# A change to a kernel

A Trainium2 kernel in Tile. Each change is traced through the code before it is run; then its result is given, and at the end why.

## The inputs

From the reference program:

~~~python
D_MODEL = 1024
BATCH = 1
SEQ = 256
DEPTH = 2
N_MIXERS = 2
N_CONV = (DEPTH + 1) // 2
N_ATTN = DEPTH // 2
CONV_WIDTH = 31
N_HEADS = 8
HEAD_DIM = D_MODEL // (2 * N_HEADS)
V_DIM = 2 * HEAD_DIM
Q_BLOCK = 128
NUM_BUCKETS = 32
MAX_EXACT = NUM_BUCKETS // 2
MAX_DISTANCE = 128
D_FF = int(math.ceil(8 * D_MODEL / 3 / 256) * 256)
PLE_DIM = 256
EPS = 1e-6
DEPTH_2 = 1
CHUNK = 64
SGU_BLOCK = 128
D_A = 1024
A_GROUPS = 8
A_GROUP_DIM = D_A // A_GROUPS
D_B = 1024
POOL_WINDOWS = (2, 4, 8, 16)
B_GROUPS = len(POOL_WINDOWS)
B_GROUP_DIM = D_B // B_GROUPS
D_C = 1024
CONV_WIDTH_2 = 3
N_BRANCH = 3
SPLIT_SIZES = (D_A, D_A, D_A, D_B, D_B, D_C, D_C, D_C, D_C, N_BRANCH * D_MODEL)
N_IN = sum(SPLIT_SIZES)
SPLIT_OFFSETS = tuple(int(o) for o in np.cumsum(SPLIT_SIZES)[:-1])
RMS_EPS = 1e-6
LN_EPS = 1e-5
_drawn_inputs = setup_inputs
def setup_inputs(seed=0):
    out = dict(first_inputs(seed))
    for name, value in second_inputs(seed + 1).items():
        if name != "x":
            out[name + "_2"] = value
    return out
def setup_inputs(seed=0):
    import zlib
    import numpy as np
    out = dict(_drawn_inputs(seed))
    spreads = {}
    factors = {'conv_b_pw1': 3.064,
     'conv_ln_b': 3.394,
     'attn_q_norm_g': 2.681,
     'attn_k_norm_g': 2.743,
     'attn_lambda_k2': 4.135,
     'ple_norm_g': 5.14,
     'sgu_ln_g_2': 8.0,
     'sgu_ln_b_2': 48.807,
     'sgu_b_2': 8.0,
     'pool_b_2': 8.0,
     'pool_scale_2': 3.62,
     'conv_b_2': 50.073,
     'attn_lambda_k1': 2.856}
    for name, (base, spread) in spreads.items():
        noise = np.random.default_rng([zlib.crc32(name.encode()), seed]).standard_normal(out[name].shape)
        drawn = base * np.exp(spread * noise) if base else spread * noise
        out[name] = __import__('jax').numpy.asarray(drawn.astype(out[name].dtype))
    for name, factor in factors.items():
        out[name] = (out[name] * factor).astype(out[name].dtype)
    return out
~~~

## The kernel

This version passes the check below.

~~~python
import math
from contextlib import ExitStack
import numpy as np
import concourse.bass as bass
import concourse.tile as tile
from concourse import mybir
from concourse._compat import with_exitstack
from concourse.masks import make_identity
F32 = mybir.dt.float32
F32R = mybir.dt.float32r
AF = mybir.ActivationFunctionType
ALU = mybir.AluOpType
AX = mybir.AxisListType
P = 128
D = 1024
S = 256
NT = S // P
KD = D // P
DFF = 2816
KF = DFF // P
TAPS = 31
HEADS = 8
HD = 64
NB = 32
EPS = 1e-6
LN_EPS = 1e-5
NEG = -1.0e30
LAMBDA_INIT = 0.8 - 0.6 * math.exp(-0.3 * 1)
WINDOWS = (2, 4, 8, 16)
RW = 384
CONV_DVE = (0, 2, 6, 7)
CONV_POOL = (1, 3)
CONV_PE = (4, 5)
LOOKAHEAD = 4
LEAD = 4
WARM = 16
FILL = 4
WAIT_RES = (9, 14)
WAIT_PLE = (14, 23)
def t5_buckets(dist):
    n = np.maximum(dist, 0)
    nf = np.maximum(n, 1).astype(np.float32)
    large = 16 + (
        np.log(nf / np.float32(16)) / np.float32(math.log(128 / 16)) * np.float32(16)
    ).astype(np.int32)
    return np.where(n < 16, n, np.minimum(large, NB - 1))
def shape_constants():
    i = np.arange(RW)
    dist = 255 - i
    hot = np.zeros((NB + 1, RW), np.float32)
    ok = dist >= 0
    hot[t5_buckets(dist)[ok], i[ok]] = 1.0
    hot[NB, ~ok] = 1.0
    s = np.arange(S)
    band = np.zeros((P, 4, 384), np.float32)
    for k, w in enumerate(WINDOWS):
        m = ((s[None, :] <= s[:, None]) & (s[None, :] > s[:, None] - w)).astype(np.float32)
        m /= np.minimum(s + 1, w).astype(np.float32)[:, None]
        m -= np.eye(S, dtype=np.float32)
        band[:, k, :S] = m[:, :P].T
        band[:, k, S:] = m[P:, P:].T
    return hot, band.reshape(P, 4 * 384)
@with_exitstack
def model_kernel(ctx: ExitStack, tc: tile.TileContext, I: dict, hot, band, out):
    nc = tc.nc
    PS = bass.MemoryType.PSUM
    def pool(name, bufs=1, **kw):
        return ctx.enter_context(tc.tile_pool(name=name, bufs=bufs, **kw))
    const = pool("const")
    p_raw = pool("raw", 4)
    p_hi = pool("whi", 8)
    p_lo = pool("wlo", 8)
    p_act = pool("act")
    p_bc = pool("bc", 2)
    p_t4 = pool("t4", 6)
    p_t2 = pool("t2", 4)
    p_sm = pool("sm", 4)
    p_acc = pool("acc", 2, space=PS)
    p_pt = pool("pt", 4, space=PS)
    p_dram = pool("dram", 1, space=bass.MemoryType.DRAM)
    n_tiles = [0]
    def nm(s):
        n_tiles[0] += 1
        return f"{s}_{n_tiles[0]}"
    def t4(shape=(P, D), dt=F32):
        return p_t4.tile(list(shape), dt, tag="t4", name=nm("t4"))
    def t2(shape=(P, 512), dt=F32):
        return p_t2.tile(list(shape), dt, tag="t2", name=nm("t2"))
    def sm(n, dt=F32):
        return p_sm.tile([P, n], dt, tag=f"sm{n}", name=nm("sm"))
    def acc():
        return p_acc.tile([P, D], F32, tag="acc", name=nm("acc"))
    def ptile():
        return p_pt.tile([P, 512], F32, tag="pt", name=nm("pt"))
    zero = const.tile([P, P], F32, name="zero")
    nc.vector.memset(zero, 0.0)
    pt = ptile()
    for _ in range(WARM):
        nc.tensor.matmul(pt[:, :P], zero, zero, start=True, stop=True)
    sig = sm(1)
    nc.scalar.activation(sig, zero[:, :1], AF.Sigmoid)
    ident = const.tile([P, P], F32, name="ident")
    make_identity(nc, ident)
    mhalf = const.tile([P, 16], F32, name="mhalf")
    nc.gpsimd.memset(mhalf, -0.5)
    def bc(src):
        t = p_bc.tile([P, D], F32, tag="bc", name=nm("bc"))
        nc.sync.dma_start(t, src.partition_broadcast(P))
        return t
    def split(dst_hi, dst_lo, src):
        nc.scalar.activation(dst_hi, src, AF.Copy)
        nc.vector.tensor_tensor(out=dst_lo, in0=src, in1=dst_hi.bitcast(F32), op=ALU.subtract)
    def split_scaled(dst_hi, dst_lo, src, f):
        nc.scalar.activation(dst_hi, src, AF.Copy, scale=f)
        nc.vector.scalar_tensor_tensor(out=dst_lo, in0=src, scalar=f, in1=dst_hi.bitcast(F32), op0=ALU.mult, op1=ALU.subtract)
    stream = []
    units = {}
    n_sub = [0]
    def add_unit(key, parts, width=1024):
        stream.append((key, parts, width))
    made = [0]
    rounding = {}
    def make_next():
        key, parts, width = stream[made[0]]
        made[0] += 1
        raw = p_raw.tile([P, 1024], F32, tag="raw", name=nm("raw"))
        for dst, src in parts:
            nc.sync.dma_start(dst(raw), src)
        hi = p_hi.tile([P, 1024], F32R, tag="whi", name=nm("whi"))
        lo = p_lo.tile([P, 1024], F32R, tag="wlo", name=nm("wlo"))
        rounding[key] = nc.scalar.activation(hi[:, :width], raw[:, :width], AF.Copy).ins
        for c in range(0, width, 512):
            s = slice(c, min(width, c + 512))
            eng = nc.gpsimd if n_sub[0] % 5 in (1, 3) else nc.vector
            n_sub[0] += 1
            eng.tensor_tensor(out=lo[:, s], in0=raw[:, s], in1=hi[:, s].bitcast(F32), op=ALU.subtract)
        units[key] = (hi, lo)
    order = {}
    def need(key):
        if not order:
            order.update((u[0], i) for i, u in enumerate(stream))
        while made[0] < min(len(stream), order[key] + 1 + LOOKAHEAD):
            make_next()
        return units[key]
    def add_full(key, w, nk=KD):
        for u in range(nk):
            add_unit((key, u), [(lambda raw: raw, w[u * P:(u + 1) * P, :])])
    def add_pair(key, wa, wb, c, n, kper):
        for u in range(KD // kper):
            add_unit((key, u), [
                (
                    lambda raw, h=h: raw.rearrange("p (k h n) -> p k h n", k=kper, h=2)[:, :, h, :],
                    w[u * kper * P:(u + 1) * kper * P, c:c + n].rearrange("(k p) n -> p k n", p=P),
                )
                for h, w in enumerate((wa, wb))
            ])
    w1 = I["conv_w_pw1"][0]
    for g in range(4):
        add_pair(("pw1", g), w1[:, :D], w1[:, D:], g * 256, 256, 2)
    add_full("pp0", I["ple_w_proj"][0], 2)
    add_full("pw2", I["conv_w_pw2"][0])
    def add_ffn(i):
        wg, wu = I["ffn_w_gate"][i], I["ffn_w_up"][i]
        for g in range(5):
            add_pair((f"gu{i}", g), wg, wu, g * 512, 512, 1)
        add_pair((f"gu{i}", 5), wg, wu, 2560, 256, 2)
        add_full(f"down{i}", I["ffn_w_down"][i], KF)
        add_full(f"ple{i}", I["ple_w_gate"][i])
    add_ffn(0)
    wqkv = I["attn_w_qkv"][0]
    for c in range(2):
        add_pair(("qk", c), wqkv[:, :D], wqkv[:, D:2 * D], c * 512, 512, 1)
    add_full("v", wqkv[:, 2 * D:])
    add_full("pp1", I["ple_w_proj"][1], 2)
    add_full("wo", I["attn_w_o"][0])
    add_ffn(1)
    win = I["w_in_2"][0]
    def add_win(j):
        add_full(("in", j), win[:, j * D:(j + 1) * D])
    for j in (1, 0, 2, 3, 4):
        add_win(j)
    for c in range(2):
        add_unit(("band", c), [(lambda raw: raw[:, :768], band[:, c * 768:(c + 1) * 768])], 768)
    add_win(5)
    for k in range(2):
        add_unit(("poolw", k), [(
            lambda raw: raw.rearrange("p (g n) -> p g n", g=4),
            I["pool_w_2"][0][:, k * P:(k + 1) * P, :].rearrange("g p n -> p g n"),
        )])
    for j in (7, 8, 6, 9):
        add_win(j)
    add_full("bra", I["w_branch_a_2"][0])
    add_win(10)
    add_full("brb", I["w_branch_b_2"][0])
    add_win(11)
    add_full("brc", I["w_branch_c_2"][0])
    add_full("wout", I["w_out_2"][0])
    count = [0]
    pending = []
    pin = [False]
    def mm(out, lhsT, rhs, **kw):
        i = nc.tensor.matmul(out, lhsT, rhs, **kw)
        if pin[0]:
            tc.keep_in_program_order(i)
            pin[0] = False
        count[0] += 1
        while pending and pending[0][0] <= count[0]:
            run_pending()
    def run_pending():
        pending.pop(0)[2](True)
        pin[0] = True
    def put_off(n, t, f):
        pending.append((count[0] + n, t, f))
        pending.sort(key=lambda x: x[0])
    def before(t):
        while any(p[1] == t for p in pending):
            run_pending()
    def mm3(accs, lh, ll, wh, wl, start, stop):
        n = len(accs)
        for b in range(n):
            mm(accs[b], lh, wh[b], start=start, stop=False)
        for b in range(n):
            mm(accs[b], lh, wl[b], start=False, stop=False)
        for b in range(n):
            mm(accs[b], ll, wh[b], start=False, stop=stop)
    def stage(keys, lhs, done, kper=1, nb=2, lead=LEAD):
        accs = [acc(), acc()]
        n = len(keys)
        nk = n * kper
        cuts = list(range(n, 0, -lead))[::-1]
        lo_u = 0
        for cut in cuts:
            us = range(lo_u, cut)
            lo_u = cut
            for t in range(NT):
                before(t)
                for u in us:
                    wh, wl = (w.rearrange("p (k b n) -> p k b n", k=kper, b=nb) for w in need(keys[u]))
                    for k in range(kper):
                        kt = u * kper + k
                        lh, ll = lhs(t, kt)
                        mm3(
                            [accs[t][:, b * 512:(b + 1) * 512] for b in range(nb)], lh, ll,
                            [wh[:, k, b] for b in range(nb)], [wl[:, k, b] for b in range(nb)],
                            kt == 0, kt == nk - 1,
                        )
                if cut == n:
                    done(t, accs[t])
    uth = p_act.tile([P, KD, S], F32R, name="uth")
    utl = p_act.tile([P, KD, S], F32R, name="utl")
    def ut(t, kt):
        return uth[:, kt, t * P:(t + 1) * P], utl[:, kt, t * P:(t + 1) * P]
    def transposed(src, n, dst, pinned=False):
        for b0 in range(0, n, 4):
            m = min(4, n - b0)
            pt = ptile()
            for b in range(m):
                i = nc.tensor.transpose(pt[:, b * P:(b + 1) * P], src[:, (b0 + b) * P:(b0 + b + 1) * P], ident)
                if pinned:
                    tc.keep_in_program_order(i)
            dst(b0, m, pt[:, :m * P].rearrange("p (b n) -> p b n", b=m))
    def into(hi, lo, t, k0=0):
        def put(b0, m, pt):
            s = (slice(None), slice(k0 + b0, k0 + b0 + m), slice(t * P, (t + 1) * P))
            split(hi[s], lo[s], pt)
        return put
    def rstd_of(ssq, n, scale, eps, post=None):
        r = sm(n)
        nc.gpsimd.tensor_scalar(out=r, in0=ssq, scalar1=scale, scalar2=eps, op0=ALU.mult, op1=ALU.add)
        r2 = sm(n)
        nc.gpsimd.tensor_tensor(out=r2, in0=r, in1=mhalf[:, :n], op=ALU.pow)
        if post is not None:
            nc.gpsimd.tensor_scalar(out=r2, in0=r2, scalar1=post, scalar2=0.0, op0=ALU.mult, op1=ALU.add)
        return r2
    def norm_stat(x):
        junk = t4()
        ssq = sm(1)
        nc.scalar.activation(junk, x, AF.Square, accum_out=ssq)
        return rstd_of(ssq, 1, 1.0 / D, EPS)
    rstd = [None, None]
    def norm_ut(t, g, update, wait):
        for c in range(2):
            s = slice(c * 512, (c + 1) * 512)
            update(s)
            u = t2()
            nc.vector.tensor_tensor(out=u, in0=h[t][:, s], in1=g[:, s], op=ALU.mult)
            put_off(wait[c], t, lambda pinned, u=u, c=c: transposed(u, 4, into(uth, utl, t, 4 * c), pinned))
        rstd[t] = norm_stat(h[t])
    h = []
    for t in range(NT):
        ht = p_act.tile([P, D], F32, name=f"h{t}")
        nc.sync.dma_start(ht, I["x"][0, t * P:(t + 1) * P, :])
        h.append(ht)
    g_conv = bc(I["conv_norm_g"][0])
    at = {}
    prt = const.tile([P, 96], F32, name="prt")
    def blocks(v):
        return v.rearrange("(j c) -> j c", c=P)
    def params(base, items):
        prow = t4((P, P))
        r0 = 0
        for name, src in items:
            n = src.shape[0]
            if src.shape[1] == HD:
                for c in range(2):
                    nc.sync.dma_start(prow[r0:r0 + n, c * HD:(c + 1) * HD], src)
            else:
                nc.sync.dma_start(prow[r0:r0 + n, :], src)
            at[name] = base + r0
            r0 += n
        pt = ptile()
        nc.tensor.transpose(pt[:, :r0], prow[:r0, :], ident[:r0, :r0])
        nc.vector.tensor_copy(prt[:, base:base + r0], pt[:, :r0])
        return base + r0
    def pcol(name, j=0):
        return prt[:, at[name] + j:at[name] + j + 1]
    base = params(0, [("b1", blocks(I["conv_b_pw1"][0])), ("dwb", blocks(I["conv_dw_b"][0]))])
    dww = t4((124, 2, P))
    nc.sync.dma_start(dww, I["conv_dw_w"][0].rearrange("k (j c) -> (k j) c", c=P).rearrange("(a r) c -> r a c", a=2))
    wdw = const.tile([P, 2, 124], F32, name="wdw")
    pt = ptile()
    for a in range(2):
        nc.tensor.transpose(pt[:, a * 124:(a + 1) * 124], dww[:, a, :], ident[:124, :124])
    nc.vector.tensor_copy(wdw, pt[:, :248].rearrange("p (a r) -> p a r", a=2))
    wdwf = wdw.rearrange("p a r -> p (a r)")
    rs = [norm_stat(h[t]) for t in range(NT)]
    for c in range(2):
        for t in range(NT):
            s = slice(c * 512, (c + 1) * 512)
            u = t2()
            nc.vector.scalar_tensor_tensor(
                out=u, in0=h[t][:, s], scalar=rs[t], in1=g_conv[:, s], op0=ALU.mult, op1=ALU.mult
            )
            transposed(u, 4, into(uth, utl, t, 4 * c))
    cbuf = p_act.tile([P, 2, KD, 288], F32, tag="bigA", name="cbuf")
    ubuf, cout = cbuf[:, 0], cbuf[:, 1]
    nc.gpsimd.memset(ubuf[:, :, 0:30], 0.0)
    def tap(k, j):
        return wdwf[:, k * KD + j:k * KD + j + 1]
    n_fill = [0]
    def filler():
        u = 3 + n_fill[0] // FILL
        n_fill[0] += 1
        return tc.issue_after(rounding[("pw1", min(u, 15) // 4), min(u, 15) % 4])
    def conv_dve(j, s0=0, n=S):
        o = cout[:, j, s0:s0 + n]
        for k in range(TAPS):
            src = ubuf[:, j, s0 + k:s0 + k + n]
            if k == 0:
                nc.vector.tensor_scalar(out=o, in0=src, scalar1=tap(k, j), scalar2=pcol("dwb", j), op0=ALU.mult, op1=ALU.add)
            else:
                nc.vector.scalar_tensor_tensor(out=o, in0=src, scalar=tap(k, j), in1=o, op0=ALU.mult, op1=ALU.add)
            yield
    prods = p_act.tile([P, 6, 4, S], F32, tag="bigB", name="prods")
    def conv_pool(j):
        tot = None
        for i, k0 in enumerate(range(0, TAPS, 4)):
            n = min(4, TAPS - k0)
            pr = prods[:, 3 * CONV_POOL.index(j) + (1 + i % 2 if i else 0)]
            for k in range(n):
                kw = dict(bias=pcol("dwb", j)) if k0 + k == 0 else {}
                with filler():
                    nc.scalar.activation(
                        pr[:, k, :], ubuf[:, j, k0 + k:k0 + k + S], AF.Identity if kw else AF.Copy, scale=tap(k0 + k, j), **kw
                    )
            if tot is None:
                tot = pr
            else:
                for k in range(0, n, 2):
                    s = slice(k, min(n, k + 2))
                    nc.gpsimd.tensor_tensor(out=tot[:, s, :], in0=tot[:, s, :], in1=pr[:, s, :], op=ALU.add)
        nc.gpsimd.tensor_tensor(out=tot[:, :2, :], in0=tot[:, :2, :], in1=tot[:, 2:, :], op=ALU.add)
        nc.gpsimd.tensor_tensor(out=cout[:, j, :S], in0=tot[:, 0, :], in1=tot[:, 1, :], op=ALU.add)
    def diags(j):
        out = []
        for k0 in range(0, TAPS, 8):
            n = min(8, TAPS - k0)
            dg = t4((P, 8, P))
            if j % 2:
                w = wdwf.rearrange("p (k j) -> p k j", j=KD)[:, k0:k0 + n, j]
                nc.gpsimd.tensor_tensor(
                    out=dg[:, :n, :], in0=ident.unsqueeze(1).to_broadcast([P, n, P]),
                    in1=w.unsqueeze(2).to_broadcast([P, n, P]), op=ALU.mult,
                )
            else:
                for k in range(n):
                    with filler():
                        nc.scalar.activation(dg[:, k, :], ident, AF.Copy, scale=tap(k0 + k, j))
            out += [dg[:, k, :] for k in range(n)]
        return out
    def conv_pe(j):
        cp = ptile()
        for k, dg in enumerate(diags(j)):
            last = nc.tensor.matmul(cp[:, :S], dg, ubuf[:, j, k:k + S], start=k == 0, stop=k == TAPS - 1)
        nc.scalar.activation(cout[:, j, :S], cp[:, :S], AF.Identity, bias=pcol("dwb", j))
        return last.ins
    def run(*gens):
        gens = list(gens)
        while gens:
            gens = [g for g in gens if next(g, 0) is None]
    for g in range(4):
        outs = []
        if g == 0:
            for jj in range(2):
                a = acc()
                outs += [(jj, half, a[:, half * 512:half * 512 + S]) for half in range(2)]
        else:
            for jj in range(2):
                a = ptile()
                outs += [(jj, half, a[:, half * S:(half + 1) * S]) for half in range(2)]
        for kts, os in [(range(2 * u, 2 * u + 2), outs) for u in range(4)] if g == 0 else [(range(KD), [o]) for o in outs]:
            for jj, half, o in os:
                c = half * 256 + jj * P
                for kt in kts:
                    wh, wl = (w[:, (kt % 2) * 512 + c:(kt % 2) * 512 + c + P] for w in need((("pw1", g), kt // 2)))
                    nc.tensor.matmul(o, wh, uth[:, kt, :], start=kt == 0, stop=False)
                    nc.tensor.matmul(o, wh, utl[:, kt, :], start=False, stop=False)
                    nc.tensor.matmul(o, wl, uth[:, kt, :], start=False, stop=kt == KD - 1)
        for jj in range(2):
            j = 2 * g + jj
            (_, _, ua), (_, _, ug) = outs[2 * jj:2 * jj + 2]
            sg = t2((P, S))
            nc.scalar.activation(sg, ug, AF.Sigmoid, bias=pcol("b1", KD + j))
            nc.vector.scalar_tensor_tensor(
                out=ubuf[:, j, 30:30 + S], in0=ua, scalar=pcol("b1", j), in1=sg, op0=ALU.add, op1=ALU.mult
            )
    for j in CONV_PE:
        last_conv = conv_pe(j)
    for j in CONV_POOL:
        conv_pool(j)
    for a, b in zip(CONV_DVE[::2], CONV_DVE[1::2]):
        run(conv_dve(a), conv_dve(b))
    if len(CONV_DVE) % 2:
        run(conv_dve(CONV_DVE[-1]))
    def ple_proj(i):
        pth = t2((P, 2, S), F32R)
        ptl = t2((P, 2, S), F32R)
        for t in range(NT):
            px = t2((P, 256))
            nc.sync.dma_start(px, I["p"][i, 0, t * P:(t + 1) * P, :])
            transposed(px, 2, into(pth, ptl, t))
        w = [need((f"pp{i}", k)) for k in range(2)]
        dst = p_act.tile([P, NT, D], F32, tag="m8", name=f"pproj{i}")
        for t in range(NT):
            for b in range(2):
                pt = ptile()
                s = slice(b * 512, (b + 1) * 512)
                for k in range(2):
                    ts = slice(t * P, (t + 1) * P)
                    mm3([pt], pth[:, k, ts], ptl[:, k, ts], [w[k][0][:, s]], [w[k][1][:, s]], k == 0, k == 1)
                nc.scalar.activation(dst[:, t, s], pt, AF.Copy)
        return dst
    pproj = ple_proj(0)
    g_ln = bc(I["conv_ln_g"][0])
    b_ln = bc(I["conv_ln_b"][0])
    for t in range(NT):
        a = acc()
        st = p_sm.tile([P, 2, 6], F32, tag="bn", name=nm("bn"))
        for c in range(2):
            for j in range(4 * c, 4 * c + 4):
                with tc.issue_after(last_conv):
                    nc.tensor.transpose(a[:, j * P:(j + 1) * P], cout[:, j, t * P:(t + 1) * P], ident)
            nc.vector.bn_stats(out=st[:, c, :], in_=a[:, c * 512:(c + 1) * 512])
        mv = sm(2)
        nc.vector.bn_aggr(out=mv, in_=st)
        r = rstd_of(mv[:, 1:2], 1, 1.0, EPS)
        for c in range(2):
            s = slice(c * 512, (c + 1) * 512)
            xn = t2()
            nc.vector.scalar_tensor_tensor(
                out=xn, in0=a[:, s], scalar=mv[:, 0:1], in1=g_ln[:, s], op0=ALU.subtract, op1=ALU.mult
            )
            nc.vector.scalar_tensor_tensor(out=xn, in0=xn, scalar=r, in1=b_ln[:, s], op0=ALU.mult, op1=ALU.add)
            def put(b0, m, pt, t=t, c=c):
                y = t2((P, m, P))
                nc.scalar.activation(y, pt, AF.Silu)
                s = (slice(None), slice(4 * c, 4 * c + 4), slice(t * P, (t + 1) * P))
                split(uth[s], utl[s], y)
            transposed(xn, 4, put)
    params(base, [
        ("cw", I["conv_w_2"][0].rearrange("k (j c) -> (k j) c", c=P)), ("cb", blocks(I["conv_b_2"][0])),
        ("sb", I["sgu_b_2"][0]), ("qg", I["attn_q_norm_g"]), ("kg", I["attn_k_norm_g"]), ("sg", I["attn_sub_norm_g"]),
    ])
    def residual(g):
        def done(t, a):
            norm_ut(t, g, lambda s: nc.vector.tensor_tensor(out=h[t][:, s], in0=a[:, s], in1=h[t][:, s], op=ALU.add), WAIT_RES)
        return done
    b_pw2 = bc(I["conv_b_pw2"][0])
    for t in range(NT):
        nc.gpsimd.tensor_tensor(out=h[t], in0=h[t], in1=b_pw2, op=ALU.add)
    g = bc(I["ffn_norm_g"][0])
    stage([("pw2", u) for u in range(KD)], ut, residual(g))
    def ffn(i):
        ath = p_act.tile([P, KF, S], F32R, tag="bigA", name=nm("ath"))
        atl = p_act.tile([P, KF, S], F32R, tag="bigB", name=nm("atl"))
        rs = list(rstd)
        for g in range(6):
            n = 512 if g < 5 else 256
            def done(t, acc, n=n, g=g):
                sg = t2((P, n))
                nc.scalar.activation(sg, acc[:, :n], AF.Silu, scale=rs[t])
                a = t2((P, n))
                nc.vector.scalar_tensor_tensor(out=a, in0=acc[:, n:2 * n], scalar=rs[t], in1=sg, op0=ALU.mult, op1=ALU.mult)
                transposed(a, n // P, into(ath, atl, t, 4 * g))
            if g < 5:
                stage([((f"gu{i}", g), u) for u in range(KD)], ut, done)
            else:
                stage([((f"gu{i}", g), u) for u in range(KD // 2)], ut, done, kper=2, nb=1, lead=LEAD // 2)
        gg = bc(I["ple_norm_g"][i])
        def at_(t, kt):
            return ath[:, kt, t * P:(t + 1) * P], atl[:, kt, t * P:(t + 1) * P]
        stage([(f"down{i}", u) for u in range(KF)], at_, residual(gg))
    def ple(i, pproj, g):
        rs = list(rstd)
        def done(t, acc):
            sg = t4()
            def update(s):
                nc.scalar.activation(sg[:, s], acc[:, s], AF.Sigmoid, scale=rs[t])
                nc.vector.tensor_tensor(out=sg[:, s], in0=sg[:, s], in1=pproj[:, t, s], op=ALU.mult)
                nc.vector.tensor_tensor(out=h[t][:, s], in0=h[t][:, s], in1=sg[:, s], op=ALU.add)
            norm_ut(t, g, update, WAIT_PLE)
        stage([(f"ple{i}", u) for u in range(KD)], ut, done)
    ffn(0)
    g = bc(I["attn_norm_g"][0])
    ple(0, pproj, g)
    lam_in = t2((P, 4, HD))
    for n, src in enumerate(("attn_lambda_q1", "attn_lambda_k1", "attn_lambda_q2", "attn_lambda_k2")):
        nc.gpsimd.dma_start(lam_in[:, n, :], I[src][0].partition_broadcast(P))
    lp = t2((P, 2, HD))
    for c in range(2):
        nc.vector.tensor_tensor(out=lp[:, c, :], in0=lam_in[:, 2 * c, :], in1=lam_in[:, 2 * c + 1, :], op=ALU.mult)
    ls = sm(2)
    nc.vector.tensor_reduce(out=ls, in_=lp, op=ALU.add, axis=AX.X)
    le = sm(2)
    nc.scalar.activation(le, ls, AF.Exp)
    lam = const.tile([P, 1], F32, name="lam")
    nc.vector.scalar_tensor_tensor(out=lam, in0=le[:, 0:1], scalar=LAMBDA_INIT, in1=le[:, 1:2], op0=ALU.add, op1=ALU.subtract)
    subg = const.tile([P, 1], F32, name="subg")
    nc.vector.tensor_scalar(out=subg, in0=pcol("sg"), scalar1=1.0 - LAMBDA_INIT, scalar2=None, op0=ALU.mult)
    hot_sb = t2((NB + 1, RW))
    nc.gpsimd.dma_start(hot_sb, hot)
    rb = const.tile([NB + 1, HEADS], F32, name="rb")
    nc.gpsimd.memset(rb[NB:NB + 1, :], NEG)
    nc.gpsimd.dma_start(rb[:NB, :], I["rel_bias"])
    pt = ptile()
    nc.tensor.matmul(pt[:HEADS, :RW], rb, hot_sb, start=True, stop=True)
    rsb = t2((HEADS, RW))
    nc.vector.tensor_copy(rsb, pt[:HEADS, :RW])
    rd = p_dram.tile([HEADS, RW], F32, name="rd")
    nc.sync.dma_start(rd, rsb)
    skew = p_dram.tile([HEADS, P * (RW + 1)], F32, name="skew")
    nc.sync.dma_start(
        skew.rearrange("h (q i) -> q h i", i=RW + 1)[:, :, :RW], rd.unsqueeze(0).to_broadcast([P, HEADS, RW])
    )
    bias = p_act.tile([P, HEADS, S], F32, tag="m8", name="bias")
    nc.sync.dma_start(bias, skew[:, P - 1:P - 1 + P * RW].rearrange("h (q k) -> q h k", k=RW)[:, :, :S])
    ah = p_act.tile([P, 3, D, 2], F32R, tag="bigA", name="attn_hi")
    al = p_act.tile([P, 3, D, 2], F32R, tag="bigB", name="attn_lo")
    ahf = ah.rearrange("p a d t -> p a (d t)")
    alf = al.rearrange("p a d t -> p a (d t)")
    qkT = [(ahf[:, n].rearrange("p (h s) -> p h s", h=HEADS), alf[:, n].rearrange("p (h s) -> p h s", h=HEADS)) for n in range(2)]
    v_h, v_l = (x[:, 2].rearrange("p (t d) -> p t d", t=NT) for x in (ahf, alf))
    def project_qk(c):
        def done(t, acc):
            for n in range(2):
                s = slice(n * 512, (n + 1) * 512)
                gcol = pcol("qg" if n == 0 else "kg")
                x = t2()
                nc.scalar.activation(x, acc[:, s], AF.Copy, scale=rstd[t])
                sq = t2()
                nc.scalar.activation(sq, acc[:, s], AF.Square, scale=rstd[t])
                ss = sm(8)
                nc.vector.tensor_reduce(out=ss, in_=sq.rearrange("p (g d) -> p g d", d=HD), op=ALU.add, axis=AX.X)
                r = rstd_of(ss, 8, 1.0 / HD, EPS, HD ** -0.5 if n == 0 else None)
                nc.vector.tensor_tensor(
                    out=x.rearrange("p (g d) -> p g d", d=HD), in0=x.rearrange("p (g d) -> p g d", d=HD),
                    in1=r.unsqueeze(2).to_broadcast([P, 8, HD]), op=ALU.mult,
                )
                def put(b0, m, pt, t=t, n=n, c=c, gcol=gcol):
                    s = (slice(None), slice(4 * c, 4 * c + 4), slice(t * P, (t + 1) * P))
                    split_scaled(qkT[n][0][s], qkT[n][1][s], pt, gcol)
                transposed(x, 4, put)
        stage([(("qk", c), u) for u in range(KD)], ut, done)
    def softmax(t, h0, nh):
        nk = P * (t + 1)
        s = t4((P, 2, nh, nk))
        mx = p_sm.tile([P, 2, nh], F32, tag="mx", name=nm("mx"))
        nmx = p_sm.tile([P, 2, nh], F32, tag="nmx", name=nm("nmx"))
        sums = p_sm.tile([P, 2, nh], F32, tag="sums", name=nm("sums"))
        for c in range(2):
            lg = ptile().rearrange("p (h k) -> p h k", h=nh)
            r = slice(c * HD, (c + 1) * HD)
            qs = slice(t * P, (t + 1) * P)
            for hh in range(nh):
                (qh, ql), (kh, kl) = ((a[r, h0 + hh, :], b[r, h0 + hh, :]) for a, b in qkT)
                o = lg[:, hh, :]
                nc.tensor.matmul(o, qh[:, qs], kh[:, :nk], start=True, stop=False)
                nc.tensor.matmul(o, qh[:, qs], kl[:, :nk], start=False, stop=False)
                nc.tensor.matmul(o, ql[:, qs], kh[:, :nk], start=False, stop=True)
            nc.vector.tensor_tensor(out=s[:, c], in0=lg, in1=bias[:, h0:h0 + nh, S - nk:], op=ALU.add)
            nc.vector.tensor_reduce(out=mx[:, c], in_=s[:, c], op=ALU.max, axis=AX.X)
            nc.vector.tensor_scalar(out=nmx[:, c], in0=mx[:, c], scalar1=-1.0, scalar2=None, op0=ALU.mult)
            for hh in range(nh):
                i = slice(hh, hh + 1)
                nc.scalar.activation(s[:, c, hh, :], s[:, c, hh, :], AF.Exp, bias=nmx[:, c, i], accum_out=sums[:, c, i])
        return s, sums
    def weights(t, nh, s, sums, dst):
        nk = P * (t + 1)
        rs = p_sm.tile([P, 2, nh], F32, tag="rs", name=nm("rs"))
        nc.vector.reciprocal(rs, sums)
        r1 = p_sm.tile([P, nh], F32, tag="r1", name=nm("r1"))
        nc.vector.tensor_scalar(out=r1, in0=rs[:, 1], scalar1=lam, scalar2=None, op0=ALU.mult)
        pt = ptile()
        for hh in range(nh):
            i = slice(hh, hh + 1)
            nc.gpsimd.tensor_scalar(
                out=s[:, 1, hh, :], in0=s[:, 1, hh, :], scalar1=r1[:, i], scalar2=0.0, op0=ALU.mult, op1=ALU.add
            )
            nc.vector.scalar_tensor_tensor(
                out=s[:, 0, hh, :], in0=s[:, 0, hh, :], scalar=rs[:, 0, i], in1=s[:, 1, hh, :], op0=ALU.mult, op1=ALU.subtract
            )
            for b in range(t + 1):
                o = hh * nk + b * P
                nc.tensor.transpose(pt[:, o:o + P], s[:, 0, hh, b * P:(b + 1) * P], ident)
        split(dst[:, 0], dst[:, 1], pt)
    def attend(t, hd, a, wh, wl):
        vs = slice(hd * P, (hd + 1) * P)
        for b in range(t + 1):
            bs = slice(b * P, (b + 1) * P)
            nc.tensor.matmul(a, wh[:, bs], v_h[:, b, vs], start=b == 0, stop=False)
            nc.tensor.matmul(a, wh[:, bs], v_l[:, b, vs], start=False, stop=False)
            nc.tensor.matmul(a, wl[:, bs], v_h[:, b, vs], start=False, stop=b == t)
    def attn_out(t, c, a):
        sq = t2()
        nc.scalar.activation(sq, a, AF.Square)
        ss = sm(4)
        nc.vector.tensor_reduce(out=ss, in_=sq.rearrange("p (g d) -> p g d", d=P), op=ALU.add, axis=AX.X)
        r = rstd_of(ss, 4, 1.0 / P, EPS)
        on = t2()
        nc.vector.tensor_tensor(
            out=on.rearrange("p (g d) -> p g d", d=P), in0=a.rearrange("p (g d) -> p g d", d=P),
            in1=r.unsqueeze(2).to_broadcast([P, 4, P]), op=ALU.mult,
        )
        def put(b0, m, pt):
            s = (slice(None), slice(4 * c, 4 * c + 4), slice(t * P, (t + 1) * P))
            split_scaled(uth[s], utl[s], pt, subg)
        transposed(on, 4, put)
    sw = {}
    ahead = []
    def finish():
        (t, h0, nh), es = ahead.pop(0)
        p = p_bc if t == 0 else p_t4
        w = p.tile([P, 2, 512], F32R, tag="bc" if t == 0 else "t4", name=nm("sw"))
        weights(t, nh, *es, w)
        for hh in range(nh):
            sw[t, h0 + hh] = w[:, :, hh * 512 // nh:(hh + 1) * 512 // nh]
    for c in range(2):
        project_qk(c)
        for st in ((0, 4 * c, 4), (1, 4 * c, 2), (1, 4 * c + 2, 2)):
            ahead.append((st, softmax(*st)))
            if len(ahead) == 2:
                finish()
    finish()
    stage([("v", u) for u in range(KD)], ut, lambda t, a: split_scaled(v_h[:, t], v_l[:, t], a, rstd[t]))
    for t in range(NT):
        a = acc()
        for hd in range(HEADS):
            w = sw[t, hd]
            attend(t, hd, a[:, hd * P:(hd + 1) * P], w[:, 0], w[:, 1])
        for c in range(2):
            attn_out(t, c, a[:, c * 512:(c + 1) * 512])
    pproj = ple_proj(1)
    g = bc(I["ffn_norm_g"][1])
    stage([("wo", u) for u in range(KD)], ut, residual(g), lead=KD)
    ffn(1)
    g = bc(I["norm_g_2"][0])
    ple(1, pproj, g)
    yth = p_act.tile([P, 3, KD, S], F32R, tag="bigA", name="yth")
    ytl = p_act.tile([P, 3, KD, S], F32R, tag="bigB", name="ytl")
    def token_major(n):
        return (x[:, n].rearrange("p k s -> p (k s)").rearrange("p (t d) -> p t d", t=NT) for x in (yth, ytl))
    rs = list(rstd)
    def project(j, done):
        stage([(("in", j), u) for u in range(KD)], ut, done)
    rs = list(rstd)
    swt = p_act.tile([P, 2, HEADS, P], F32R, tag="m8", name="swt")
    for b0 in range(0, 8, 4):
        sw = t2((P, 4, P))
        nc.gpsimd.dma_start(sw, I["sgu_w_2"][0, b0:b0 + 4].rearrange("g i j -> i g j"))
        nc.gpsimd.memset(sw[0:64, :, 64:128], 0.0)
        def put(_, m, pt, b0=b0):
            split(swt[:, 0, b0:b0 + 4, :], swt[:, 1, b0:b0 + 4, :], pt)
        transposed(sw.rearrange("p g j -> p (g j)"), 4, put)
    g_ln = bc(I["sgu_ln_g_2"][0])
    b_ln = bc(I["sgu_ln_b_2"][0])
    vh, vl = token_major(2)
    def done(t, a):
        v = t4()
        nc.scalar.activation(v, a, AF.Gelu_apprx_tanh, scale=rs[t])
        st = p_sm.tile([P, 2, 6], F32, tag="bn", name=nm("bn"))
        for c in range(2):
            nc.vector.bn_stats(out=st[:, c, :], in_=v[:, c * 512:(c + 1) * 512])
        mv = sm(2)
        nc.vector.bn_aggr(out=mv, in_=st)
        r = rstd_of(mv[:, 1:2], 1, 1.0, LN_EPS)
        nc.vector.tensor_scalar(out=v, in0=v, scalar1=mv[:, 0:1], scalar2=r, op0=ALU.subtract, op1=ALU.mult)
        nc.gpsimd.tensor_tensor(out=v, in0=v, in1=g_ln, op=ALU.mult)
        nc.gpsimd.tensor_tensor(out=v, in0=v, in1=b_ln, op=ALU.add)
        split(vh[:, t], vl[:, t], v)
    project(1, done)
    us = []
    def done(t, a):
        us.append(t4())
        nc.scalar.activation(us[t], a, AF.Gelu_apprx_tanh, scale=rs[t])
    project(0, done)
    def done(t, a):
        z = t4()
        nc.scalar.activation(z, a, AF.Silu, scale=rs[t])
        nc.gpsimd.tensor_tensor(out=us[t], in0=us[t], in1=z, op=ALU.mult)
    project(2, done)
    for t in range(NT):
        a = acc()
        for gi in range(8):
            o = a[:, gi * P:(gi + 1) * P]
            vs = slice(gi * P, (gi + 1) * P)
            nc.tensor.matmul(o, swt[:, 0, gi, :], vh[:, t, vs], start=True, stop=False)
            nc.tensor.matmul(o, swt[:, 0, gi, :], vl[:, t, vs], start=False, stop=False)
            nc.tensor.matmul(o, swt[:, 1, gi, :], vh[:, t, vs], start=False, stop=True)
        ya = t4()
        for gi in range(8):
            vs = slice(gi * P, (gi + 1) * P)
            nc.vector.scalar_tensor_tensor(
                out=ya[:, vs], in0=a[:, vs], scalar=pcol("sb", gi), in1=us[t][:, vs], op0=ALU.add, op1=ALU.mult
            )
        transposed(ya, KD, into(yth[:, 0], ytl[:, 0], t))
    ph, pl = token_major(1)
    project(3, lambda t, a: split_scaled(ph[:, t], pl[:, t], a, rs[t]))
    p_b = bc(I["pool_b_2"][0])
    p_s = bc(I["pool_scale_2"][0])
    zs = []
    def done(t, a):
        zs.append(t4())
        nc.scalar.activation(zs[t], a, AF.Silu, scale=rs[t])
        nc.gpsimd.tensor_tensor(out=zs[t], in0=zs[t], in1=p_s, op=ALU.mult)
    project(4, done)
    bands = []
    for c in range(2):
        bh, bl = (x[:, :768].rearrange("p (w s) -> p w s", w=2) for x in need(("band", c)))
        bands += [(bh[:, w], bl[:, w]) for w in range(2)]
    dth, dtl = yth[:, 2], ytl[:, 2]
    for w in range(4):
        bh, bl = bands[w]
        pt = ptile()
        for jj in range(2):
            cs = slice((2 * w + jj) * P, (2 * w + jj + 1) * P)
            o = pt[:, jj * S:(jj + 1) * S]
            nc.tensor.matmul(o, ph[:, 0, cs], bh[:, :S], start=True, stop=False)
            nc.tensor.matmul(o, ph[:, 0, cs], bl[:, :S], start=False, stop=False)
            nc.tensor.matmul(o, pl[:, 0, cs], bh[:, :S], start=False, stop=False)
            o = pt[:, jj * S + P:(jj + 1) * S]
            nc.tensor.matmul(o, ph[:, 1, cs], bh[:, S:], start=False, stop=False)
            nc.tensor.matmul(o, ph[:, 1, cs], bl[:, S:], start=False, stop=False)
            nc.tensor.matmul(o, pl[:, 1, cs], bh[:, S:], start=False, stop=True)
        s = slice(2 * w, 2 * w + 2)
        split(dth[:, s, :], dtl[:, s, :], pt.rearrange("p (j s) -> p j s", j=2))
    chs = []
    def done(t, a):
        chs.append(t4())
        nc.scalar.activation(chs[t], a, AF.Copy, scale=rs[t])
    project(5, done)
    pw = [[x.rearrange("p (g n) -> p g n", g=4) for x in need(("poolw", k))] for k in range(2)]
    for t in range(NT):
        a = acc()
        for w in range(4):
            for k in range(2):
                s = slice(t * P, (t + 1) * P)
                mm3([a[:, w * 256:(w + 1) * 256]], dth[:, 2 * w + k, s], dtl[:, 2 * w + k, s],
                    [pw[k][0][:, w]], [pw[k][1][:, w]], k == 0, k == 1)
        yb = t4()
        nc.vector.tensor_tensor(out=yb, in0=a, in1=p_b, op=ALU.add)
        nc.gpsimd.tensor_tensor(out=yb, in0=yb, in1=zs[t], op=ALU.mult)
        transposed(yb, KD, into(yth[:, 1], ytl[:, 1], t))
    m1 = p_act.tile([P, KD, 2 + S], F32, tag="m8", name="m1")
    nc.gpsimd.memset(m1[:, :, 0:2], 0.0)
    def done(t, a):
        nc.vector.scalar_tensor_tensor(out=chs[t], in0=a, scalar=rs[t], in1=chs[t], op0=ALU.mult, op1=ALU.mult)
        def put(b0, m, pt):
            nc.scalar.activation(m1[:, b0:b0 + m, 2 + t * P:2 + (t + 1) * P], pt, AF.Copy)
        transposed(chs[t], KD, put)
    project(7, done)
    zs2 = []
    def done(t, a):
        zs2.append(t4())
        nc.scalar.activation(zs2[t], a, AF.Silu, scale=rs[t])
    project(8, done)
    project(6, lambda t, a: nc.vector.scalar_tensor_tensor(
        out=zs2[t], in0=a, scalar=rs[t], in1=zs2[t], op0=ALU.mult, op1=ALU.mult
    ))
    for j0 in range(0, KD, 2):
        pt = ptile().rearrange("p (j s) -> p j s", j=2)
        for jj in range(2):
            for t in range(NT):
                nc.tensor.transpose(pt[:, jj, t * P:(t + 1) * P], zs2[t][:, (j0 + jj) * P:(j0 + jj + 1) * P], ident)
        y = t2((P, 2, S))
        for k in range(3):
            for jj in range(2):
                j = j0 + jj
                w = pcol("cw", k * KD + j)
                src = m1[:, j, k:k + S]
                if k == 0:
                    nc.vector.tensor_scalar(out=y[:, jj, :], in0=src, scalar1=w, scalar2=pcol("cb", j), op0=ALU.mult, op1=ALU.add)
                else:
                    nc.vector.scalar_tensor_tensor(out=y[:, jj, :], in0=src, scalar=w, in1=y[:, jj, :], op0=ALU.mult, op1=ALU.add)
        nc.vector.tensor_tensor(out=y, in0=pt, in1=y, op=ALU.mult)
        split(yth[:, 2, j0:j0 + 2, :], ytl[:, 2, j0:j0 + 2, :], y)
    merged = [None, None]
    for n, br in enumerate(("bra", "brb", "brc")):
        gs = []
        def done(t, a):
            gs.append(t4())
            nc.scalar.activation(gs[t], a, AF.Sigmoid, scale=rs[t])
        project(9 + n, done)
        def yt(t, kt, n=n):
            s = slice(t * P, (t + 1) * P)
            return yth[:, n, kt, s], ytl[:, n, kt, s]
        def done(t, a):
            for c in range(2):
                s = slice(c * 512, (c + 1) * 512)
                nc.vector.tensor_tensor(out=gs[t][:, s], in0=a[:, s], in1=gs[t][:, s], op=ALU.mult)
                if n:
                    eng = nc.gpsimd if n == 1 else nc.vector
                    eng.tensor_tensor(out=gs[t][:, s], in0=gs[t][:, s], in1=merged[t][:, s], op=ALU.add)
                if n == 2:
                    transposed(gs[t][:, s], 4, into(uth, utl, t, 4 * c))
            merged[t] = gs[t]
        stage([(br, u) for u in range(KD)], yt, done)
    accs = [acc(), acc()]
    g = bc(I["final_g_2"])
    w = [need(("wout", kt)) for kt in range(KD)]
    for t, cols in ((0, (0, 1)), (1, (0,)), (1, (1,))):
        for kt in range(KD):
            cs = [slice(c * 512, (c + 1) * 512) for c in cols]
            mm3([accs[t][:, c] for c in cs], *ut(t, kt), *([x[:, c] for c in cs] for x in w[kt]), kt == 0, kt == KD - 1)
    halves = [slice(c * 512, (c + 1) * 512) for c in range(2)]
    for t in range(NT):
        ss = sm(2)
        for c, s in enumerate(halves):
            nc.vector.tensor_tensor(out=h[t][:, s], in0=accs[t][:, s], in1=h[t][:, s], op=ALU.add)
            nc.scalar.activation(t2(), h[t][:, s], AF.Square, accum_out=ss[:, c:c + 1])
        ssq = sm(1)
        nc.vector.tensor_tensor(out=ssq, in0=ss[:, 0:1], in1=ss[:, 1:2], op=ALU.add)
        r = rstd_of(ssq, 1, 1.0 / D, EPS)
        o = t4()
        a, b = halves
        nc.vector.tensor_tensor(out=o[:, a], in0=h[t][:, a], in1=g[:, a], op=ALU.mult)
        nc.scalar.activation(o[:, a], o[:, a], AF.Copy, scale=r)
        nc.vector.scalar_tensor_tensor(out=o[:, b], in0=h[t][:, b], scalar=r, in1=g[:, b], op0=ALU.mult, op1=ALU.mult)
        for s in halves:
            nc.sync.dma_start(out[0, t * P:(t + 1) * P, s], o[:, s])
_INS = [
    "x", "p", "conv_norm_g", "conv_w_pw1", "conv_b_pw1", "conv_dw_w", "conv_dw_b", "conv_ln_g", "conv_ln_b",
    "conv_w_pw2", "conv_b_pw2", "attn_norm_g", "attn_w_qkv", "attn_q_norm_g", "attn_k_norm_g",
    "attn_lambda_q1", "attn_lambda_k1", "attn_lambda_q2", "attn_lambda_k2", "attn_sub_norm_g", "attn_w_o",
    "rel_bias", "ffn_norm_g", "ffn_w_gate", "ffn_w_up", "ffn_w_down", "ple_norm_g", "ple_w_gate", "ple_w_proj",
    "norm_g_2", "w_in_2", "sgu_ln_g_2", "sgu_ln_b_2", "sgu_w_2", "sgu_b_2", "pool_w_2", "pool_b_2",
    "pool_scale_2", "conv_w_2", "conv_b_2", "w_branch_a_2", "w_branch_b_2", "w_branch_c_2", "w_out_2",
    "final_g_2",
]
def kernel(**inputs):
    import concourse.bacc as bacc
    from concourse.bass_utils import run_bass_kernel_spmd
    nc = bacc.Bacc("TRN2", target_bir_lowering=False, num_devices=1)
    arrays = {f"in_{n}": np.ascontiguousarray(inputs[n]) for n in _INS}
    arrays["c_hot"], arrays["c_band"] = shape_constants()
    aps = {
        n: nc.dram_tensor(n, a.shape, mybir.dt.from_np(a.dtype), kind="ExternalInput").ap() for n, a in arrays.items()
    }
    out = nc.dram_tensor("out", (1, S, D), F32, kind="ExternalOutput").ap()
    with tile.TileContext(nc, schedule_with_timeline_sim=True) as tc:
        model_kernel(tc, {n: aps[f"in_{n}"] for n in _INS}, aps["c_hot"], aps["c_band"], out)
    r = run_bass_kernel_spmd(nc, [arrays], core_ids=[0])
    return r.results[0]["out"]
~~~

## The check

Each version is built for the chip and then run in the instruction-level simulator with its race detector on. The run must end, and the outputs must be finite and agree with the reference within bounds. A version can fail by a data race, a semaphore race, a deadlock, NaN or inf, wrong values, a read of memory that it has not written, or a refusal by the build. The simulator fills memory that was never written with NaN and refuses most reads of bytes that still belong to an earlier tile. Tile gives a tile its slot at its first write; tiles of one tag take their slots in the order in which the code first writes them, while other ready work may be reordered; a deadlock over slots is found when the kernel is built.

## Change 1, to the kernel above

~~~diff
--- before.py
+++ after.py
@@ -36,7 +36,7 @@
 WARM = 16
 FILL = 4
 WAIT_RES = (9, 14)
-WAIT_PLE = (14, 23)
+WAIT_PLE = (22, 30)
 def t5_buckets(dist):
     n = np.maximum(dist, 0)
     nf = np.maximum(n, 1).astype(np.float32)
~~~

### Trace

1. The diff has one hunk: `WAIT_PLE = (14, 23)` becomes `(22, 30)`. The pair reaches `norm_ut` only through `ple(i, pproj, g)`. It decides after how many `mm` calls the postponed `transposed(u, 4, into(uth, utl, t, 4*c), pinned)` is emitted. Touched: lifetimes of the `u` tiles (tag `t2`, 4 slots), the code position of their `ptile()` (tag `pt`, 4 slots), and the writes of `uth`/`utl`. No shape or semaphore is named.

2. Counting the ple stage. It has 8 keys and `lead=4`, so `cuts` is [4, 8]. Each unit calls `mm3` with two accumulators, which is 6 `mm` calls, so one t in one cut takes 24. Let C be the count when `done(0)` runs at cut 8.
 - Old: u00 is due at C+14 and u01 at C+23. Both are emitted inside t=1's 24 calls.
 - New: u00 is due at C+22 and is emitted. u01 is due at C+30, but t=1 ends at C+24, so u01 stays in `pending`.
 - `done(1)` then adds u10 at C+46 and u11 at C+54.

3. Could `uth` be overwritten too early, or read stale? The u00 transposes write only t=0 columns, `uth[:, 0:4, 0:128]`, after t=0's last ple matmuls. In the next stage `before(t)` loops `while any(p[1] == t for p in pending)`. `before(0)` therefore emits u01 ahead of t=0's matmuls. During t=0's first 24 calls (C+24 to C+48), u10 is emitted at C+46, and `before(1)` emits u11. Every column is written in the code before its read, and Tile tracks those dependencies. Values are unaffected.

4. Do the `t2` slots hold? Inside ple, `sg` and `junk` are `t4`, so `t2` carries only u tiles. At the end of `ple(0, pproj, g)` the tiles without emitted readers are u01, u10 and u11, three of 4 slots. u00's slot frees after its transposes.

5. The code after `ple(0, ...)` and before `project_qk(0)` first-writes, in order, `lam_in`, `lp`, `hot_sb`, `rsb`, all tag `t2`. Nothing there calls `mm` or `before`: the `rb` product is a plain `nc.tensor.matmul`, so `count` does not move and `pending` is not drained.
 - `lam_in` takes the fourth slot.
 - `lp` needs a slot at `nc.vector.tensor_tensor(out=lp[:, c, :], in0=lam_in[:, 2 * c, :], ...)`. That instruction reads `lam_in`, so `lam_in` cannot be released first. The other holders are u01, u10 and u11.

6. Can the scheduler hoist u01's transposes, which come later in the code, ahead of `lp`? Their inputs are ready, and other ready work may be reordered. They first-write a new `pt` tile, though. Between `lp` and them the code has `pt = ptile()` with `nc.tensor.matmul(pt[:HEADS, :RW], rb, hot_sb, ...)`, and tiles of tag `pt` are first written in code order. That matmul must go first, and it reads `hot_sb`, a `t2` tile first-written after `lp`. The transposes are also passed to `tc.keep_in_program_order(i)`, because `run_pending` calls `[2](True)`, which points the same way.
 The cycle: `lp` waits for a slot from u01 (or u10, u11); u01's transposes wait for the `rb` matmul's `pt`; that matmul waits for `hot_sb`; `hot_sb` waits behind `lp`. u10 and u11 come later still and give no way out.

7. Does this model also condemn the old numbers? Before the change u01 was already emitted, so the live tiles were u10 and u11. `lam_in` and `lp` filled the other two slots, `hot_sb` took `lam_in`'s slot once `lp` was computed, and `rsb` took a slot freed by `lp` after its reduce. This closes with exactly no spare slot, so the one extra held tile is decisive.

8. The remaining place is `ple(1, ...)`. Again three u tiles are held, and `sw` takes the fourth slot. `transposed(sw...)` follows at once and is not postponed, so its `pt` precedes u01's and the second `sw` reuses the first one's slot. After that `project(1, done)` calls `before(0)`. No cycle forms here, and `done` uses `t4`.

9. Weighing: no race and no value change was found, and the size of every pool is unchanged. The slot cycle at `lp` after `ple(0)` does not depend on timing, since three postponed tiles plus `lam_in` fill tag `t2` and the only releases sit behind `hot_sb`. The forecast is a deadlock over slots, found when the kernel is built.

Verdict before the run: it deadlocks (chance of passing: 4 in 100).

### Result

The version deadlocked.

~~~text
DeadlockException: Deadlock detected!
Tile whi_530_3309 (needed by I-3311, InstActivation from kernel.py::131) is waiting for a slot of tag 'whi' of pool 'whi' (bufs=8); all of that tag's slots are held by whi_479_3050, whi_482_3064, whi_485_3078, whi_488_3092, whi_516_3215, whi_519_3229, whi_522_3243, whi_525_3257.
Tile raw_593_3598 (needed by I-3599, InstDMACopy from kernel.py::128) is waiting for a slot of tag 'raw' of pool 'raw' (bufs=4); all of that tag's slots are held by raw_529_3306, raw_532_3320, raw_535_3334, raw_538_3348.
Tile t2_506_3175 (needed by I-3176, InstTensorTensor from kernel.py::531) is waiting for a slot of tag 't2' of pool 't2' (bufs=4); all of that tag's slots are held by t2_492_3112, t2_499_3156, t2_500_3161, t2_505_3170.
If the tiles on a line above must be live at the same time, raise bufs= for their tag or give some of them another tag.
  line 879, in kernel: with tile.TileContext(nc, schedule_with_timeline_sim=True) as tc:
~~~

## Trying a fix

Steps 5 and 6 found this fault: `t2_506_3175` is `lp`; `t2_505_3170` is `lam_in`, and `t2_492_3112`, `t2_499_3156`, `t2_500_3161` are u01, u10, u11. Moving `lam_in` to tag `t4` leaves `lp` the fourth slot and keeps `WAIT_PLE` at (22, 30).

~~~diff
--- before.py
+++ after.py
@@ -524,5 +524,5 @@
     g = bc(I["attn_norm_g"][0])
     ple(0, pproj, g)
-    lam_in = t2((P, 4, HD))
+    lam_in = t4((P, 4, HD))
     for n, src in enumerate(("attn_lambda_q1", "attn_lambda_k1", "attn_lambda_q2", "attn_lambda_k2")):
         nc.gpsimd.dma_start(lam_in[:, n, :], I[src][0].partition_broadcast(P))
~~~

With three `t2` slots held, `lp`, `hot_sb` and `rsb` pass through the fourth in turn: the reduce frees `lp`, the `rb` matmul frees `hot_sb`. `before(0)` then emits u01. In `t4`, the 256 floats of `lam_in` fit a slot of 1024, and the `sg` and `junk` tiles before it free without it. No pool grows. The risk is a further slot cycle around `ple(1, ...)`, where step 8 found none. Chance of passing: 88 in 100.

The patched version passed the check.

The pass confirms that freeing one `t2` slot at `lp` removes the cycle, that the later `ple(1, ...)` builds, and that the outputs stay within the bounds; the patched version was not run on a chip. The patch cures the fault for the check and keeps `WAIT_PLE` whole. It gives up one `t4` slot while `lam_in` lives. Raising `bufs` of `p_t2` to 5 is another place, untested and subject to SBUF space.

## Why change 1 failed

Two parts of the rule come from the setup: a tile takes its slot at its first write, and tiles of one tag are first written in code order. The third is that the slots of `lam_in` and the u tiles here return only after the tile's last reader. A reader put off past the next first writes of its tag may depend on them only if the slots left are enough for those writes.

Before the change, the due count of 23 kept u01's transposes inside the 24 calls of t=1, so of the u tiles only u10 and u11 were held at `lp`. The `pt` link of step 6 follows from the rule on code order; the message, which lists waits for slots, names no `pt` tile.

On a chip. The build stops while the instructions are being ordered, so no program exists and nothing reaches a chip.

The trace in hindsight. Steps 2, 5 and 6 decided it: 24 calls against a due count of 30, then a fourth slot that `lam_in` could not return before `lp` was written.

The body of `tc.keep_in_program_order(i)`, which step 6 names, is not printed; the `pt` order carries the cycle without it. Step 8's finding that `ple(1, ...)` forms no cycle was not reached by the failing build, and the patched version's pass agrees with it. Step 7's count of two held tiles agrees with the pass of the earlier kernel.

To carry over. When a change delays the emission of a tile's last reader, count which tiles of that tag are still unread when the next section first-writes the same tag. If the slots left are too few for those writes, check whether the delayed reader has to wait for anything in or behind that section, be it data, a pinned order or the code order of another tag's first writes.
